# A change to a kernel

A Trainium2 kernel in raw Bass. Each change is traced through the code before it is run; then its result is given, and at the end why.

## The inputs

From the reference program:

~~~python
D_MODEL = 1024
BATCH = 1
SEQ = 256
DEPTH = 2
HG_HEADS = 4
HG_DIM = 128
HG_WIDTH = HG_HEADS * HG_DIM
HG_CHUNK = 64
AT_HEADS = 4
AT_DIM = 64
AT_WIDTH = AT_HEADS * AT_DIM
MOBA_BLOCK = 256
MOBA_TOPK = 3
MOBA_QBLOCK = 64
REL_BUCKETS = 32
REL_MAX_DIST = 1024
CV_GROUPS = 4
CV_WIDTH = CV_GROUPS * 64
CV_KERNEL = 3
D_MIX = HG_WIDTH + AT_WIDTH + CV_WIDTH
D_IN = 4 * HG_WIDTH + 3 * AT_WIDTH + 3 * CV_WIDTH
D_FF = 2816
EPS = 1e-6
kernel_name = 'hybrid_hgrn2_moba_shortconv'
_drawn_inputs = setup_inputs
def setup_inputs(seed: int = 0) -> dict:
    key = jax.random.key(seed)
    ks = jax.random.split(key, 16)
    f32 = jnp.float32
    def nrm(k, shape, fan_in):
        return jax.random.normal(k, shape, f32) * (fan_in ** -0.5)
    return {
        'x': jax.random.normal(ks[0], (BATCH, SEQ, D_MODEL), f32),
        'norm_w': 1.0 + 0.05 * jax.random.normal(ks[1], (DEPTH, 6, D_MODEL), f32),
        'ffn1_wg': nrm(ks[2], (DEPTH, D_MODEL, D_FF), D_MODEL),
        'ffn1_wu': nrm(ks[3], (DEPTH, D_MODEL, D_FF), D_MODEL),
        'ffn1_wd': nrm(ks[4], (DEPTH, D_FF, D_MODEL), D_FF),
        'mix_w_in': nrm(ks[5], (DEPTH, D_MODEL, D_IN), D_MODEL),
        'mix_w_out': nrm(ks[6], (DEPTH, D_MIX, D_MODEL), D_MIX),
        'hg_lb': jax.random.normal(ks[7], (DEPTH, HG_WIDTH), f32),
        'hg_norm_w': 1.0 + 0.05 * jax.random.normal(ks[8], (DEPTH, HG_DIM), f32),
        'conv_w': nrm(ks[9], (DEPTH, CV_KERNEL, CV_WIDTH), CV_KERNEL),
        'ffn2_wg': nrm(ks[10], (DEPTH, D_MODEL, D_FF), D_MODEL),
        'ffn2_wu': nrm(ks[11], (DEPTH, D_MODEL, D_FF), D_MODEL),
        'ffn2_wd': nrm(ks[12], (DEPTH, D_FF, D_MODEL), D_FF),
        'rel_bias': 0.5 * jax.random.normal(ks[13], (REL_BUCKETS, AT_HEADS), f32),
    }
def setup_inputs(seed=0):
    import zlib
    import numpy as np
    out = dict(_drawn_inputs(seed))
    spreads = {}
    factors = {}
    for name, (base, spread) in spreads.items():
        noise = np.random.default_rng([zlib.crc32(name.encode()), seed]).standard_normal(out[name].shape)
        drawn = base * np.exp(spread * noise) if base else spread * noise
        out[name] = __import__('jax').numpy.asarray(drawn.astype(out[name].dtype))
    for name, factor in factors.items():
        out[name] = (out[name] * factor).astype(out[name].dtype)
    return out
~~~

## The kernel

This version passes the check below. Parts that the changes do not touch are left out, as marked.

~~~python
from contextlib import ExitStack
import math
import concourse.bass as bass
from concourse import mybir
LAYERS, SEQ, DM, DFF = 2, 256, 1024, 2816
P = 128
TILES = SEQ // P
KT = DM // P
HG_HEADS, AT_HEADS, AT_DIM = 4, 4, 64
HG_WIDTH, AT_WIDTH, CV_WIDTH, TAPS = HG_HEADS * P, AT_HEADS * AT_DIM, 256, 3
BUCKETS, MAX_DIST = 32, 1024
EPS = 1e-6
NORMS = 6
FT = DFF // P
RING = 6
HALF = 512
FFN_UNITS = 3 * FT
W_IN_BLOCKS = {"hq": 0, "hf": 4, "hi": 8, "hg": 12, "aq": 16, "ak": 18, "av": 20, "cb": 22, "cc": 24, "ch": 26}
PAIRS = [("hf", 0), ("hf", 2), ("hq", 0), ("hq", 2), ("aq", 0), ("ak", 0), ("av", 0), ("hi", 0), ("hi", 2),
         ("hg", 0), ("hg", 2), ("cc", 0), ("ch", 0), ("cb", 0)]
TOKEN_MAJOR = ("hi", "av")
OUT_ORDER = [4, 5, 6, 7, 0, 1, 2, 3]
NPAIR = len(PAIRS)
MIX_UNITS = 2 * NPAIR + KT
UNITS = 2 * FFN_UNITS + MIX_UNITS
FFN_BASE = [0, FFN_UNITS + MIX_UNITS]
MIX_BASE = FFN_UNITS
LEAD = 5
LEVELS = [64, 32, 16, 8, 4, 2, 1]
NLV = len(LEVELS)
FIRST_LEVEL_STEP = 3
FROM = 1
MASKED = -1e30
ACT_STEPS, DVE_STEPS = 34, 266
E_MAX = 1e30
def bucket(dist):
    dist = max(dist, 0)
    exact = BUCKETS // 2
    if dist < exact:
        return dist
    return min(BUCKETS - 1, exact + int(math.log(dist / exact) / math.log(MAX_DIST / exact) * (BUCKETS - exact)))
class Count:
    def __init__(self, semaphore, *rounds):
        self.semaphore, self.rounds, self.n, self.loops = semaphore, rounds, 0, []
    def enter(self, register):
        self.loops.append((register, self.n))
    def leave(self, times):
        each = self.rounds[len(self.loops) - 1]
        _, before = self.loops.pop()
        assert self.n - before == each, (self.n - before, each)
        self.n = before + each * times
    def done(self, instruction):
        instruction.then_inc(self.semaphore, 1)
        self.n += 1
    def wait(self, engine):
        value = self.n
        for (register, _), each in zip(self.loops, self.rounds):
            value = register * each + value
        engine.wait_ge(self.semaphore, value)
def trunk(nc, x_in, norm_w, f1_wg, f1_wu, f1_wd, w_in, w_out, hg_lb, hg_nw, conv_w,
          f2_wg, f2_wu, f2_wd, rel_bias, dist_onehot, out, bias_scratch):
    f32, f32r, u32 = mybir.dt.float32, mybir.dt.float32r, mybir.dt.uint32
    ALU, ACT, AX = mybir.AluOpType, mybir.ActivationFunctionType, mybir.AxisListType
    ffn_w = [(f1_wg, f1_wu, f1_wd), (f2_wg, f2_wu, f2_wd)]
    with ExitStack() as ctx:
        def sb(name, shape, dt=f32):
            return ctx.enter_context(nc.sbuf_tensor(name, shape, dt))
        def sem(name):
            return ctx.enter_context(nc.semaphore(name))
# ... lines 70 to 81 left out
        bias = sb("bias", [P, AT_HEADS, 2 * P])
        relb = sb("relb", [BUCKETS, AT_HEADS])
        onehot = sb("onehot", [BUCKETS, 3 * P])
# ... lines 85 to 90 left out
        lb = sb("lb", [P, 2 * HG_HEADS])
        cw = sb("cw", [P, TAPS * 2])
        hnw = sb("hnw", [P, 1])
        eps_c = sb("eps_c", [P, 1])
        st = sb("st", [P, TILES, 8])
        spare = sb("spare", [P, 4])
        Q = sb("Q", [P, HG_HEADS, SEQ])
        B = sb("B", [P, HG_HEADS, SEQ])
        K = sb("K", [P, HG_HEADS, SEQ])
        D = sb("D", [P, HG_HEADS, SEQ])
        KL = sb("KL", [P, HG_HEADS, SEQ])
        QL = sb("QL", [P, HALF])
        S = sb("S", [P, HG_HEADS * TILES, P])
        S10 = sb("S10", [P, HG_HEADS, P])
        V = sb("V", [P, TILES, HG_WIDTH])
        G = sb("G", [P, HG_HEADS, SEQ])
        AQ = sb("AQ", [P, 2, SEQ])
        KZ = sb("KZ", [P, AT_HEADS, SEQ])
        AV = sb("AV", [P, TILES, AT_WIDTH])
        PA = sb("PA", [P, AT_HEADS, P])
        PB = sb("PB", [P, AT_HEADS, SEQ])
        PTA = sb("PTA", [P, AT_HEADS, P])
        PTB = sb("PTB", [P, 2, AT_HEADS, P])
        C = sb("C", [P, 2, SEQ])
        U = sb("U", [P, 2, SEQ + 2])
        Y = sb("Y", [P, 2, SEQ])
# ... lines 117 to 120 left out
        flat = lambda t: t[:, :, :].rearrange("p h t -> p (h t)")
        xn = [flat(D), flat(KL)]
        tmp = [flat(Q), flat(B)]
        junk = flat(V)
        ff = [flat(K)[:, 0:HALF], flat(K)[:, HALF:2 * HALF]]
        Z = ctx.enter_context(nc.psum_tensor("Z", [P, 2, HALF], f32))
        ACC = ctx.enter_context(nc.psum_tensor("ACC", [P, 4, HALF], f32))
        AUX = ctx.enter_context(nc.psum_tensor("AUX", [P, 2, HALF], f32))
        raw_loaded = [sem(f"raw_loaded{i}") for i in range(RING)]
        hi_done, split_done, unit_used = sem("hi_done"), sem("split_done"), sem("unit_used")
        consts_loaded, x_loaded, onehot_loaded = sem("consts_loaded"), sem("x_loaded"), sem("onehot_loaded")
        nw_loaded = [sem(f"nw_loaded{i}") for i in range(3)]
        pool_chain, consts_ready, bias_ready = sem("pool_chain"), sem("consts_ready"), sem("bias_ready")
        brow_ps, brow_sb, scratch_written, hankel_loaded = (
            sem("brow_ps"), sem("brow_sb"), sem("scratch_written"), sem("hankel_loaded"))
        bias_ps, bias_sb, lb_shifted, lb_exp = sem("bias_ps"), sem("bias_sb"), sem("lb_shifted"), sem("lb_exp")
        rs_raw, xn_ready, xpose_done, xhi_done, xlo_done = (
            sem("rs_raw"), sem("xn_ready"), sem("xpose_done"), sem("xhi_done"), sem("xlo_done"))
        acc_ready, x_done = sem("acc_ready"), sem("x_done")
        e_ready, z_free, h_ready = sem("e_ready"), sem("z_free"), sem("h_ready")
        act_chain, dve_chain = sem("act_chain"), sem("dve_chain")
        z_evac, r2_ready, logf_ready = sem("z_evac"), sem("r2_ready"), sem("logf_ready")
        exponents, decays, level_in, level_ps, level_out = (
            sem("exponents"), sem("decays"), sem("level_in"), sem("level_ps"), sem("level_out"))
        qk_ps, logits, probs, pnorm, pT_ps, pT, at_ps = (
            sem("qk_ps"), sem("logits"), sem("probs"), sem("pnorm"), sem("pT_ps"), sem("pT"), sem("at_ps"))
        gate_e, gate_done, conv_in, mix_f, mix_hi, mix_lo = (
            sem("gate_e"), sem("gate_done"), sem("conv_in"), sem("mix_f"), sem("mix_hi"), sem("mix_lo"))
        o_ps, o_sq, ss_ps, o_rs, out_done = sem("o_ps"), sem("o_sq"), sem("ss_ps"), sem("o_rs"), sem("out_done")
        block = ctx.enter_context(nc.Block())
        @block.sync
        def _(sp):
            def load(layer, u, src, more=0, rounds=0, slots=1):
                if u < RING and rounds == 0:
                    sp.wait_ge(split_done, layer * (UNITS + u - RING + 1) + FROM)
                else:
                    if slots:
                        sp.wait_ge(split_done, layer * UNITS + more + (u - RING + slots) + FROM)
                sp.dma_start(raw[:, u % RING, :].rearrange("p (k n) -> p k n", n=src.shape[-1]), src)\
                  .then_inc(raw_loaded[u % RING], 16)
            def cols(w, layer, c):
                n = w.shape[2]
                return bass.AP(tensor=w.tensor, offset=sp.snap(layer * (w.shape[1] * n) + c),
                               ap=[[n, P], [P * n, KT], [1, P]])
            def rows(w, layer, r):
                n = w.shape[2]
                return bass.AP(tensor=w.tensor, offset=sp.snap(layer * (w.shape[1] * n) + r * n),
                               ap=[[n, P], [P * n, 1], [1, n]])
            with sp.Fori(0, LAYERS) as layer:
                def ffn(f):
                    wg, wu, wd = ffn_w[f]
                    base = FFN_BASE[f]
                    load(layer, base + 0, cols(wg, layer, 0))
                    load(layer, base + 1, cols(wu, layer, 0))
                    load(layer, base + 2, cols(wg, layer, P))
                    load(layer, base + 3, cols(wu, layer, P))
                    load(layer, base + 4, rows(wd, layer, 0))
                    with sp.Fori(0, (FT - 2) // 2) as j:
                        for i in range(2):
                            at = (base + 5 + 3 * i)
                            load(layer, at, cols(wg, layer, j * (2 * P) + (2 + i) * P), j * RING, 1)
                            load(layer, at + 1, cols(wu, layer, j * (2 * P) + (2 + i) * P), j * RING, 1)
                            load(layer, at + 2, rows(wd, layer, j * (2 * P) + (1 + i) * P), j * RING, 1)
                    load(layer, base + FFN_UNITS - 1, rows(wd, layer, DFF - P))
                ffn(0)
                starts = [(W_IN_BLOCKS[name] + first + c) * P for name, first in PAIRS for c in range(2)]
                starts += [kt * P for kt in OUT_ORDER] + [None]
                for i, start in enumerate(starts[:-1]):
                    load(layer, MIX_BASE + i, cols(w_in, layer, start) if i < 2 * NPAIR else rows(w_out, layer, start),
                         slots=0 if start == 0 else 2 if starts[i + 1] == 0 else 1)
                ffn(1)
            for t in range(TILES):
                sp.wait_ge(x_done, LAYERS * NORMS - TILES + t + 1 + FROM)
                sp.dma_start(out[0, t * P:(t + 1) * P, :], x[:, t, :]).then_inc(out_done, 16)
            sp.wait_ge(out_done, 16 * TILES)
        @block.gpsimd
        def _(pool):
            chained = [0]
            def link(ins):
                ins.then_inc(pool_chain, 1)
                chained[0] += 1
                pool.wait_ge(pool_chain, chained[0])
            def norm_load(i, layer):
                row = norm_w[bass.ds(layer, 1), i:i + 1, :].rearrange("a b n -> (a b) n")
                pool.dma_start(nw[:, i % 3, :], row.broadcast_to([P, DM])).then_inc(nw_loaded[i % 3], 16)
# ... lines 206 to 231 left out
            pool.affine_select(out=bias[:, :, :], in_=bias[:, :, :], compare_op=ALU.is_ge, fill=MASKED, base=P,
                               pattern=[[0, AT_HEADS], [-1, 2 * P]], channel_multiplier=1).then_inc(bias_ready, 1)
            with pool.Fori(0, LAYERS) as layer:
                for i in range(NORMS):
                    j = i - 3
                    back = layer * NORMS + 2 * (j // 2) + 2 if j >= 0 else layer * (NORMS + 2 * (j // 2) + 2)
                    pool.wait_ge(x_done if j % 2 else xn_ready, back + FROM)
                    norm_load(i, layer)
            for i in range(3):
                pool.wait_ge(nw_loaded[i], 16 * 2 * LAYERS)
        @block.scalar
        def _(act):
            chain = Count(act_chain, ACT_STEPS)
            act.dma_start(lb_raw[:, :, :], hg_lb.rearrange("l (h p) -> p l h", p=P),
                          allow_slow_non_contiguous=True).then_inc(consts_loaded, 16)
            act.dma_start(cw_all[:, :, :].rearrange("p l (w c) -> p (l w) c", c=2),
                          conv_w.rearrange("l w (c p) -> p (l w) c", p=P), allow_slow_non_contiguous=True).then_inc(consts_loaded, 16)
            act.dma_start(nw_all[:, :], hg_nw.rearrange("l p -> p l"), allow_slow_non_contiguous=True).then_inc(consts_loaded, 16)
            act.dma_start(relb[:, :], rel_bias).then_inc(onehot_loaded, 16)
            act.dma_start(onehot[:, :], dist_onehot).then_inc(onehot_loaded, 16)
            act.dma_start(x[:, :, :], x_in[0].rearrange("(t p) n -> p t n", p=P)).then_inc(x_loaded, 16)
            act.wait_ge(lb_shifted, 1)
            act.activation(lb_tmp[:, 1:3, :], lb_tmp[:, 1:3, :], ACT.Exp).then_inc(lb_exp, 1)
            act.wait_ge(x_loaded, 16)
            act.wait_ge(consts_ready, 1)
            with act.Fori(0, LAYERS) as layer:
                chain.enter(layer)
                def U_(u, more=0):
                    return layer * UNITS + more + u
                def split(u, more=0, rounds=0):
                    act.wait_ge(raw_loaded[u % RING], (layer * (UNITS // RING) + rounds + (u // RING + 1)) * 16)
                    act.wait_ge(unit_used, (layer * UNITS if u < RING else U_(u - RING + 1, more)) + FROM)
                    act.activation(wsp[:, u % RING, 0, :], raw[:, u % RING, :], ACT.Copy).then_inc(hi_done, 1)
                def inverse_rms(src, t, n):
                    chain.done(act.activation(junk, src, ACT.Square, accum_out=st[:, t, 0:1]))
                    chain.wait(act)
                    chain.done(act.activation(st[:, t, 1:2], st[:, t, 0:1], ACT.Ln, bias=eps_c[:, :], scale=1.0 / DM))
                    chain.wait(act)
                    act.activation(st[:, t, 2:3], st[:, t, 1:2], ACT.Exp, scale=-0.5).then_inc(rs_raw, 1)
                def pre(s):
                    for t in range(TILES):
                        act.wait_ge(x_done, layer * NORMS + 2 * s + (0 if s == 0 else t - 1) + FROM)
                        inverse_rms(x[:, t, :], t, s)
                    for t in range(TILES):
                        for h in range(2):
                            act.wait_ge(xpose_done, layer * 12 + 4 * s + 2 * t + h + 1)
                            act.activation(xT[:, 0, 4 * h:4 * h + 4, t * P:(t + 1) * P],
                                           AUX[:, h, :].rearrange("p (k n) -> p k n", k=4), ACT.Copy)\
                               .then_inc(xhi_done, 1)
                def post(s):
                    for t in range(TILES):
                        if t == 0:
                            act.wait_ge(acc_ready, layer * 3 + s + 1)
                        else:
                            act.wait_ge(unit_used, U_((FFN_UNITS, FFN_BASE[1], UNITS)[s]) + FROM)
                        inverse_rms(ACC[:, 2 * t:2 * t + 2, :].rearrange("p a b -> p (a b)"), t, s)
                def ffn(f):
                    base = FFN_BASE[f]
                    def gate(g, more=0):
                        used = 3 * g if g else 1
                        act.wait_ge(unit_used, U_(base + used + 1, more) + FROM)
                        act.activation(ff[g % 2][:, 0:SEQ], Z[:, g % 2, 0:SEQ], ACT.Exp, scale=-1.0)\
                           .then_inc(e_ready, 1)
                    for g in range(2):
                        gate(g)
                        for i in range(3):
                            split(base + LEAD + 3 * g + i)
                    with act.Fori(0, (FT - 4) // 2) as j:
                        for g in range(2, 4):
                            gate(g, j * RING)
                            for i in range(3):
                                split(base + LEAD + 3 * g + i, j * RING, j)
                    last = FT - 2
                    gate(last)
                    split(base + FFN_UNITS - 1)
                    if f == 0:
                        split(base + FFN_UNITS)
                    gate(last + 1)
                    if f == 0:
                        for i in range(1, LEAD):
                            split(base + FFN_UNITS + i)
                def mixer():
                    base = MIX_BASE
                    def evac(p, dst, src):
                        act.activation(dst, src, ACT.Copy).then_inc(z_evac, 1)
                    for q in range(NPAIR + KT // 2):
                        if q < NPAIR:
# ... lines 319 to 322 left out
                            if name == "hf":
                                act.activation(K[:, first:first + 2, :], two, ACT.Exp, scale=-1.0).then_inc(z_evac, 1)
                            elif name == "hq":
                                evac(q, Q[:, first:first + 2, :], two)
# ... lines 327 to 333 left out
                            elif name == "hi":
                                evac(q, V[:, :, first * P:(first + 2) * P], two)
                            elif name == "hg":
                                act.activation(G[:, first:first + 2, :], two, ACT.Exp, scale=-1.0).then_inc(gate_e, 1)
                            elif name == "cc":
                                evac(q, C[:, :, :], two)
                        if q == 1:
                            act.wait_ge(r2_ready, layer + 1)
                            for h in range(HG_HEADS):
                                act.activation(B[:, h, :], D[:, h, :], ACT.Ln, bias=lb[:, h:h + 1])\
                                   .then_inc(logf_ready, 1)
                        n = q - FIRST_LEVEL_STEP
                        if 0 <= n <= NLV:
                            act.wait_ge(exponents, layer * (NLV + 1) + n + 1)
                            if n < NLV:
                                v = flat(D).rearrange("p (g q m) -> p g q m", q=2, m=LEVELS[n])
                                chain.done(act.activation(v[:, :, 0, :], v[:, :, 0, :], ACT.Exp, scale=-1.0))
                                act.activation(v[:, :, 1, :], v[:, :, 1, :], ACT.Exp).then_inc(decays, 1)
                            else:
                                chain.done(act.activation(D[:, :, 0:P], D[:, :, 0:P], ACT.Exp, scale=-1.0))
                                act.activation(D[:, :, P:SEQ], B[:, :, P:SEQ], ACT.Exp).then_inc(decays, 1)
                        if q == 7:
                            act.wait_ge(logits, layer + 1)
                            for h in range(AT_HEADS):
                                act.activation(PA[:, h, :], PA[:, h, :], ACT.Exp, bias=snmax[:, h:h + 1],
                                               accum_out=ssum[:, h:h + 1]).then_inc(probs, 1)
                                act.activation(PB[:, h, :], PB[:, h, :], ACT.Exp, bias=snmax[:, 4 + h:5 + h],
                                               accum_out=ssum[:, 4 + h:5 + h]).then_inc(probs, 1)
                        if q == 10:
                            act.wait_ge(pT_ps, layer + 1)
# ... lines 364 to 385 left out
                        if q == NPAIR + 1:
                            act.wait_ge(mix_f, layer * 2 + 2)
                            act.activation(mixT[:, 0, 0:4, :], Q[:, :, :], ACT.Copy).then_inc(mix_hi, 1)
                for u in range(LEAD):
                    split(u)
# ... lines 391 to 399 left out
                chain.leave(LAYERS)
        @block.vector
        def _(dve):
            chain = Count(dve_chain, DVE_STEPS, 8)
            def link(ins):
                chain.done(ins)
                chain.wait(dve)
            for i, started in enumerate((split_done, xn_ready, x_done)):
                dve.memset(spare[:, i:i + 1], 0.0).then_inc(started, FROM)
            dve.wait_ge(brow_ps, 1)
            dve.tensor_copy(brow[:, :], AUX[0:AT_HEADS, 0, 0:3 * P]).then_inc(brow_sb, 1)
            dve.wait_ge(consts_loaded, 48)
            a = [lb_raw[:, l, :] for l in range(LAYERS)]
            mx, e0, e1, tot, rec, s0, s1, cum = [lb_tmp[:, i, :] for i in range(8)]
            link(dve.tensor_tensor(mx, a[0], a[1], ALU.max))
            link(dve.tensor_tensor(e0, a[0], mx, ALU.subtract))
            dve.tensor_tensor(e1, a[1], mx, ALU.subtract).then_inc(lb_shifted, 1)
            dve.wait_ge(lb_exp, 1)
            link(dve.tensor_tensor(tot, e0, e1, ALU.add))
# ... lines 419 to 425 left out
            dve.wait_ge(bias_ps, 1)
            dve.tensor_copy(bias[:, :, :].rearrange("p (a h) u -> p a (h u)", a=2), ACC[:, 0:2, :]).then_inc(bias_sb, 1)
            dve.wait_ge(consts_ready, 2)
            with dve.Fori(0, LAYERS) as layer:
                chain.enter(layer)
                def U_(u, more=0):
                    return layer * UNITS + more + u
                def split(u, more=0):
                    dve.wait_ge(hi_done, U_(u + 1, more))
                    dve.tensor_tensor(wsp[:, u % RING, 1, :], raw[:, u % RING, :],
                                      wsp[:, u % RING, 0, :].bitcast(f32), ALU.subtract).then_inc(split_done, 1)
                def refine(t, n, factor):
                    dve.wait_ge(rs_raw, layer * 12 + n + 1)
                    v, y = st[:, t, 3:4], st[:, t, 2:3]
                    link(dve.tensor_scalar(v, st[:, t, 0:1], 1.0 / DM, EPS, ALU.mult, ALU.add))
                    link(dve.scalar_tensor_tensor(st[:, t, 4:5], v, y, y, ALU.mult, ALU.mult))
                    link(dve.tensor_scalar(st[:, t, 5:6], st[:, t, 4:5], -0.5 * factor, 1.5 * factor, ALU.mult, ALU.add))
                    link(dve.tensor_tensor(st[:, t, 6:7], st[:, t, 5:6], y, ALU.mult))
                    return st[:, t, 6:7]
                def weights_of(i):
                    dve.wait_ge(nw_loaded[i % 3], (layer * 2 + (i // 3 + 1)) * 16)
                    return nw[:, i % 3, :]
                def pre(s):
                    w = weights_of(2 * s)
                    for t in range(TILES):
                        r = refine(t, 4 * s + t, 1.0)
                        dve.scalar_tensor_tensor(xn[t], x[:, t, :], r, w, ALU.mult, ALU.mult).then_inc(xn_ready, 1)
                    for t in range(TILES):
                        for h in range(2):
                            dve.wait_ge(xhi_done, layer * 12 + 4 * s + 2 * t + h + 1)
                            at = slice(t * P, (t + 1) * P)
                            dve.tensor_tensor(xT[:, 1, 4 * h:4 * h + 4, at],
                                              AUX[:, h, :].rearrange("p (k n) -> p k n", k=4),
                                              xT[:, 0, 4 * h:4 * h + 4, at].bitcast(f32), ALU.subtract)\
                               .then_inc(xlo_done, 1)
                def post(s, factor):
                    w = weights_of(2 * s + 1)
                    for t in range(TILES):
                        r = refine(t, 4 * s + 2 + t, factor)
                        link(dve.scalar_tensor_tensor(tmp[t], ACC[:, 2 * t:2 * t + 2, :].rearrange("p a b -> p (a b)"),
                                                      r, w, ALU.mult, ALU.mult))
                        dve.tensor_tensor(x[:, t, :], x[:, t, :], tmp[t], ALU.add).then_inc(x_done, 1)
                def ffn(f):
                    base = FFN_BASE[f]
                    def hidden(g, more=0, rounds=0):
                        dve.wait_ge(e_ready, layer * (2 * FT) + rounds + (FT * f + g + 1))
                        e, h = ff[g % 2][:, 0:SEQ], ff[g % 2][:, SEQ:2 * SEQ]
                        link(dve.tensor_scalar(e, e, 1.0, None, ALU.add))
                        link(dve.reciprocal(e, e))
                        link(dve.tensor_tensor(e, Z[:, g % 2, 0:SEQ], e, ALU.mult))
                        chain.done(dve.tensor_tensor(h, Z[:, g % 2, SEQ:2 * SEQ], e, ALU.mult))
                        chain.wait(dve)
                        if g >= 2:
                            dve.wait_ge(unit_used, U_(base + 4 + 3 * (g - 2) + 1, more) + FROM)
                        dve.tensor_copy(hT[:, g % 2, 0, :], h).then_inc(z_free, 1)
                        dve.wait_ge(z_free, layer * (2 * FT) + rounds + (FT * f + g + 1))
                        dve.tensor_tensor(hT[:, g % 2, 1, :], h, hT[:, g % 2, 0, :].bitcast(f32), ALU.subtract)\
                           .then_inc(h_ready, 1)
                    for g in range(2):
                        hidden(g)
                        for i in range(3):
                            split(base + LEAD + 3 * g + i)
                    with dve.Fori(0, (FT - 4) // 2) as j:
                        chain.enter(j)
                        for g in range(2, 4):
                            hidden(g, j * RING, j * 2)
                            for i in range(3):
                                split(base + LEAD + 3 * g + i, j * RING)
                        chain.leave((FT - 4) // 2)
                    last = FT - 2
                    hidden(last)
                    split(base + FFN_UNITS - 1)
                    if f == 0:
                        split(base + FFN_UNITS)
                    hidden(last + 1)
                    if f == 0:
                        for i in range(1, LEAD):
                            split(base + FFN_UNITS + i)
                def mixer():
# ... lines 505 to 507 left out
                    for q in range(NPAIR + KT // 2):
                        if q == 1:
                            dve.wait_ge(z_evac, layer * 10 + 2)
                            link(dve.tensor_scalar(flat(D), flat(K), E_MAX, 1.0, ALU.min, ALU.add))
                            link(dve.reciprocal(flat(B), flat(D)))
                            for h in range(HG_HEADS):
                                ins = dve.tensor_scalar(D[:, h, :], B[:, h, :], lb[:, HG_HEADS + h:HG_HEADS + h + 1],
                                                        None, ALU.mult)
                                if h < HG_HEADS - 1:
                                    chain.done(ins)
                            ins.then_inc(r2_ready, 1)
                            dve.wait_ge(r2_ready, layer + 1)
                            link(dve.scalar_tensor_tensor(flat(K), flat(K), E_MAX, flat(D), ALU.min, ALU.mult))
                        if q == 2:
                            dve.wait_ge(logf_ready, layer * HG_HEADS + HG_HEADS)
                            link(dve.tensor_tensor_scan(flat(B), keep[:, :, :].rearrange("p g t -> p (g t)"), flat(B),
                                                        0.0, ALU.mult, ALU.add))
                        n = q - FIRST_LEVEL_STEP
                        if 1 <= n <= NLV:
                            dve.wait_ge(level_in, layer * (NLV + 1) + n)
                        if 0 <= n < NLV:
# ... lines 529 to 531 left out
                            dve.tensor_tensor(o, v, v[:, :, m - 1:m].broadcast_to([P, 512 // m, 2 * m]),
                                              ALU.subtract).then_inc(exponents, 1)
                        if n == NLV:
                            dve.tensor_tensor(D[:, :, 0:P], B[:, :, 0:P],
# ... lines 536 to 575 left out
                        if q == 6:
# ... lines 577 to 586 left out
                            link(dve.reduce_max(smax[:, 4:8], PB[:, :, :], AX.X))
                            dve.tensor_scalar(snmax[:, :], smax[:, :], -1.0, None, ALU.mult).then_inc(logits, 1)
                        if q == 8:
                            dve.wait_ge(probs, layer * 8 + 8)
# ... lines 591 to 593 left out
                            dve.tensor_tensor(PB[:, :, :], PB[:, :, :], srec[:, 4:8].rearrange(
                                "p (h a) -> p h a", a=1).broadcast_to([P, 4, SEQ]), ALU.mult).then_inc(pnorm, 1)
                        if q < NPAIR and PAIRS[q][0] == "hg":
                            i = PAIRS[q][1]
                            dve.wait_ge(gate_e, layer * 2 + i // 2 + 1)
                            part = G[:, i:i + 2, :]
                            link(dve.tensor_scalar(part, part, 1.0, None, ALU.add))
                            link(dve.reciprocal(part, part))
                            dve.tensor_tensor(part, z_of(q), part, ALU.mult).then_inc(gate_done, 1)
                        if q == 12:
                            dve.wait_ge(mix_hi, layer * 3 + 1)
                            dve.tensor_tensor(mixT[:, 1, 4:6, :], AUX[:, 1, :].rearrange("p (a t) -> p a t", a=2),
                                              mixT[:, 0, 4:6, :].bitcast(f32), ALU.subtract).then_inc(mix_lo, 1)
                            dve.wait_ge(z_evac, layer * 10 + 10)
                            dve.wait_ge(unit_used, U_(base + 2 * q + 2) + FROM)
                            dve.tensor_tensor(U[:, :, 2:], z_of(q), C[:, :, :], ALU.mult).then_inc(conv_in, 1)
                            dve.wait_ge(conv_in, layer + 1)
                            tap = lambda i, c_: cw[:, 2 * i + c_:2 * i + c_ + 1]
                            for c_ in range(2):
                                chain.done(dve.tensor_scalar(Y[:, c_, :], U[:, c_, 2:], tap(2, c_), None, ALU.mult))
                            for i in (1, 0):
                                chain.wait(dve)
                                for c_ in range(2):
                                    chain.done(dve.scalar_tensor_tensor(Y[:, c_, :], U[:, c_, i:i + SEQ], tap(i, c_),
# ... lines 618 to 651 left out
        @block.tensor
        def _(pe):
            pe.wait_ge(onehot_loaded, 32)
            pe.matmul(AUX[0:AT_HEADS, 0, 0:3 * P], relb[:, :], onehot[:, :], start=True, stop=True).then_inc(brow_ps, 1)
            pe.wait_ge(hankel_loaded, 16)
            pe.wait_ge(consts_ready, 2)
            for a in range(2):
                if a:
                    ins.then_inc(unit_used, FROM)
                ins = pe.matmul(ACC[:, a, :], flip[:, :], S[:, 4 * a:4 * a + 4, :].rearrange("p g t -> p (g t)"),
                                start=True, stop=True)
            ins.then_inc(bias_ps, 1)
            PRODUCTS = ((0, 0), (0, 1), (1, 0))
            with pe.Fori(0, LAYERS) as layer:
                def U_(u, more=0):
                    return layer * UNITS + more + u
                def feature_major(dst, u, more=0):
                    pe.wait_ge(split_done, U_(u + 1, more) + FROM)
                    for k in range(KT):
                        for a, b in PRODUCTS:
                            ins = pe.matmul(dst, wsp[:, u % RING, a, k * P:(k + 1) * P], xT[:, b, k, :],
                                            start=(k == 0 and a + b == 0), stop=(k == KT - 1 and a == 1))
                    ins.then_inc(unit_used, 1)
                def token_major(dst, u):
                    pe.wait_ge(split_done, U_(u + 2) + FROM)
                    s = u % RING
                    for t in range(TILES):
# ... lines 679 to 696 left out
                def pre(s):
                    for t in range(TILES):
                        pe.wait_ge(xn_ready, layer * NORMS + 2 * s + t + 1 + FROM)
                        for h in range(2):
                            if t:
                                pe.wait_ge(xlo_done, layer * 12 + 4 * s + h + 1)
                            for k in range(4):
                                ins = pe.transpose(AUX[:, h, k * P:(k + 1) * P],
                                                   xn[t][:, (4 * h + k) * P:(4 * h + k + 1) * P], ident[:, :])
                            ins.then_inc(xpose_done, 1)
                    pe.wait_ge(xlo_done, layer * 12 + 4 * s + 4)
                def ffn(f):
                    base = FFN_BASE[f]
                    def gate_up(g, more=0, rounds=0):
                        u = base + (3 * g - 1 if g else 0)
                        if g >= 2:
                            pe.wait_ge(z_free, layer * (2 * FT) + rounds + (FT * f + g - 1))
                        feature_major(Z[:, g % 2, 0:SEQ], u, more)
                        feature_major(Z[:, g % 2, SEQ:2 * SEQ], u + 1, more)
                    def down_of(g, more=0, rounds=0, first=False, last=False):
                        pe.wait_ge(h_ready, layer * (2 * FT) + rounds + (FT * f + g + 1))
                        down(hT[:, g % 2], base + (4 + 3 * g if g < FT - 1 else FFN_UNITS - 1), first, last, more)
                    gate_up(0)
                    gate_up(1)
                    down_of(0, first=True)
                    with pe.Fori(0, (FT - 2) // 2) as j:
                        for g in range(2, 4):
                            gate_up(g, j * RING, j * 2)
                            down_of(g - 1, j * RING, j * 2)
                    down_of(FT - 1, last=True)
# ... lines 727 to 812 left out
INPUTS = ["x", "norm_w", "ffn1_wg", "ffn1_wu", "ffn1_wd", "mix_w_in", "mix_w_out", "hg_lb", "hg_norm_w", "conv_w",
          "ffn2_wg", "ffn2_wu", "ffn2_wd", "rel_bias"]
def kernel(**inputs):
# ... lines 816 to 823 left out
    args = [nc.dram_tensor(n, a.shape, f32, kind="ExternalInput").ap() for n, a in arrays.items()]
    out = nc.dram_tensor("out_0", (1, SEQ, DM), f32, kind="ExternalOutput").ap()
    scratch = nc.dram_tensor("bias_scratch", (AT_HEADS, 3 * P), f32, kind="Internal").ap()
# ... lines 827 to 830 left out
~~~

## The check

Each version is built for the chip and then run in the instruction-level simulator with its race detector on. The run must end, and the outputs must be finite and agree with the reference within bounds. A version can fail by a data race, a semaphore race, a deadlock, NaN or inf, wrong values, a read of memory that it has not written, or a refusal by the build. The simulator fills memory that was never written with NaN and refuses most reads of bytes that still belong to an earlier tile.

## Change 1, to the kernel above

~~~diff
--- before.py
+++ after.py
@@ -31,8 +31,8 @@
 FIRST_LEVEL_STEP = 3
 FROM = 1
 MASKED = -1e30
-ACT_STEPS, DVE_STEPS = 34, 266
-E_MAX = 1e30
+ACT_STEPS, DVE_STEPS = 17, 246
+E_MAX = 2.0 ** 60
 def bucket(dist):
     dist = max(dist, 0)
     exact = BUCKETS // 2
@@ -59,7 +59,7 @@
         engine.wait_ge(self.semaphore, value)
 def trunk(nc, x_in, norm_w, f1_wg, f1_wu, f1_wd, w_in, w_out, hg_lb, hg_nw, conv_w,
           f2_wg, f2_wu, f2_wd, rel_bias, dist_onehot, out, bias_scratch):
-    f32, f32r, u32 = mybir.dt.float32, mybir.dt.float32r, mybir.dt.uint32
+    f32, f32r, u32, i32 = mybir.dt.float32, mybir.dt.float32r, mybir.dt.uint32, mybir.dt.int32
     ALU, ACT, AX = mybir.AluOpType, mybir.ActivationFunctionType, mybir.AxisListType
     ffn_w = [(f1_wg, f1_wu, f1_wd), (f2_wg, f2_wu, f2_wd)]
     with ExitStack() as ctx:
@@ -121,7 +121,7 @@
         flat = lambda t: t[:, :, :].rearrange("p h t -> p (h t)")
         xn = [flat(D), flat(KL)]
         tmp = [flat(Q), flat(B)]
-        junk = flat(V)
+        junk = [flat(V), flat(G)]
         ff = [flat(K)[:, 0:HALF], flat(K)[:, HALF:2 * HALF]]
         Z = ctx.enter_context(nc.psum_tensor("Z", [P, 2, HALF], f32))
         ACC = ctx.enter_context(nc.psum_tensor("ACC", [P, 4, HALF], f32))
@@ -134,18 +134,18 @@
         brow_ps, brow_sb, scratch_written, hankel_loaded = (
             sem("brow_ps"), sem("brow_sb"), sem("scratch_written"), sem("hankel_loaded"))
         bias_ps, bias_sb, lb_shifted, lb_exp = sem("bias_ps"), sem("bias_sb"), sem("lb_shifted"), sem("lb_exp")
-        rs_raw, xn_ready, xpose_done, xhi_done, xlo_done = (
-            sem("rs_raw"), sem("xn_ready"), sem("xpose_done"), sem("xhi_done"), sem("xlo_done"))
+        sq_ready, xn_ready, xpose_done, xhi_done, xlo_done = (
+            sem("sq_ready"), sem("xn_ready"), sem("xpose_done"), sem("xhi_done"), sem("xlo_done"))
         acc_ready, x_done = sem("acc_ready"), sem("x_done")
-        e_ready, z_free, h_ready = sem("e_ready"), sem("z_free"), sem("h_ready")
+        tanh_ready, z_free, h_ready = sem("tanh_ready"), sem("z_free"), sem("h_ready")
         act_chain, dve_chain = sem("act_chain"), sem("dve_chain")
-        z_evac, r2_ready, logf_ready = sem("z_evac"), sem("r2_ready"), sem("logf_ready")
+        z_evac, e_clamped, logs_ready = sem("z_evac"), sem("e_clamped"), sem("logs_ready")
         exponents, decays, level_in, level_ps, level_out = (
             sem("exponents"), sem("decays"), sem("level_in"), sem("level_ps"), sem("level_out"))
         qk_ps, logits, probs, pnorm, pT_ps, pT, at_ps = (
             sem("qk_ps"), sem("logits"), sem("probs"), sem("pnorm"), sem("pT_ps"), sem("pT"), sem("at_ps"))
-        gate_e, gate_done, conv_in, mix_f, mix_hi, mix_lo = (
-            sem("gate_e"), sem("gate_done"), sem("conv_in"), sem("mix_f"), sem("mix_hi"), sem("mix_lo"))
+        gate_e, gate_clamped, gate_sigmoid, gate_done, conv_in, mix_f, mix_hi, mix_lo = (
+            sem("gate_e"), sem("gate_clamped"), sem("gate_sigmoid"), sem("gate_done"), sem("conv_in"), sem("mix_f"), sem("mix_hi"), sem("mix_lo"))
         o_ps, o_sq, ss_ps, o_rs, out_done = sem("o_ps"), sem("o_sq"), sem("ss_ps"), sem("o_rs"), sem("out_done")
         block = ctx.enter_context(nc.Block())
         @block.sync
@@ -166,6 +166,8 @@
                 n = w.shape[2]
                 return bass.AP(tensor=w.tensor, offset=sp.snap(layer * (w.shape[1] * n) + r * n),
                                ap=[[n, P], [P * n, 1], [1, n]])
+            sp.dma_start(onehot[:, :], dist_onehot).then_inc(onehot_loaded, 16)
+            sp.dma_start(relb[:, :], rel_bias).then_inc(onehot_loaded, 16)
             with sp.Fori(0, LAYERS) as layer:
                 def ffn(f):
                     wg, wu, wd = ffn_w[f]
@@ -242,14 +244,12 @@
         @block.scalar
         def _(act):
             chain = Count(act_chain, ACT_STEPS)
+            act.dma_start(x[:, :, :], x_in[0].rearrange("(t p) n -> p t n", p=P)).then_inc(x_loaded, 16)
             act.dma_start(lb_raw[:, :, :], hg_lb.rearrange("l (h p) -> p l h", p=P),
                           allow_slow_non_contiguous=True).then_inc(consts_loaded, 16)
             act.dma_start(cw_all[:, :, :].rearrange("p l (w c) -> p (l w) c", c=2),
                           conv_w.rearrange("l w (c p) -> p (l w) c", p=P), allow_slow_non_contiguous=True).then_inc(consts_loaded, 16)
             act.dma_start(nw_all[:, :], hg_nw.rearrange("l p -> p l"), allow_slow_non_contiguous=True).then_inc(consts_loaded, 16)
-            act.dma_start(relb[:, :], rel_bias).then_inc(onehot_loaded, 16)
-            act.dma_start(onehot[:, :], dist_onehot).then_inc(onehot_loaded, 16)
-            act.dma_start(x[:, :, :], x_in[0].rearrange("(t p) n -> p t n", p=P)).then_inc(x_loaded, 16)
             act.wait_ge(lb_shifted, 1)
             act.activation(lb_tmp[:, 1:3, :], lb_tmp[:, 1:3, :], ACT.Exp).then_inc(lb_exp, 1)
             act.wait_ge(x_loaded, 16)
@@ -262,16 +262,12 @@
                     act.wait_ge(raw_loaded[u % RING], (layer * (UNITS // RING) + rounds + (u // RING + 1)) * 16)
                     act.wait_ge(unit_used, (layer * UNITS if u < RING else U_(u - RING + 1, more)) + FROM)
                     act.activation(wsp[:, u % RING, 0, :], raw[:, u % RING, :], ACT.Copy).then_inc(hi_done, 1)
-                def inverse_rms(src, t, n):
-                    chain.done(act.activation(junk, src, ACT.Square, accum_out=st[:, t, 0:1]))
-                    chain.wait(act)
-                    chain.done(act.activation(st[:, t, 1:2], st[:, t, 0:1], ACT.Ln, bias=eps_c[:, :], scale=1.0 / DM))
-                    chain.wait(act)
-                    act.activation(st[:, t, 2:3], st[:, t, 1:2], ACT.Exp, scale=-0.5).then_inc(rs_raw, 1)
+                def squares(src, t):
+                    act.activation(junk[t], src, ACT.Square, accum_out=st[:, t, 0:1]).then_inc(sq_ready, 1)
                 def pre(s):
                     for t in range(TILES):
                         act.wait_ge(x_done, layer * NORMS + 2 * s + (0 if s == 0 else t - 1) + FROM)
-                        inverse_rms(x[:, t, :], t, s)
+                        squares(x[:, t, :], t)
                     for t in range(TILES):
                         for h in range(2):
                             act.wait_ge(xpose_done, layer * 12 + 4 * s + 2 * t + h + 1)
@@ -284,14 +280,14 @@
                             act.wait_ge(acc_ready, layer * 3 + s + 1)
                         else:
                             act.wait_ge(unit_used, U_((FFN_UNITS, FFN_BASE[1], UNITS)[s]) + FROM)
-                        inverse_rms(ACC[:, 2 * t:2 * t + 2, :].rearrange("p a b -> p (a b)"), t, s)
+                        squares(ACC[:, 2 * t:2 * t + 2, :].rearrange("p a b -> p (a b)"), t)
                 def ffn(f):
                     base = FFN_BASE[f]
                     def gate(g, more=0):
                         used = 3 * g if g else 1
                         act.wait_ge(unit_used, U_(base + used + 1, more) + FROM)
-                        act.activation(ff[g % 2][:, 0:SEQ], Z[:, g % 2, 0:SEQ], ACT.Exp, scale=-1.0)\
-                           .then_inc(e_ready, 1)
+                        act.activation(ff[g % 2][:, 0:SEQ], Z[:, g % 2, 0:SEQ], ACT.Tanh, scale=0.5)\
+                           .then_inc(tanh_ready, 1)
                     for g in range(2):
                         gate(g)
                         for i in range(3):
@@ -334,14 +330,22 @@
                             elif name == "hi":
                                 evac(q, V[:, :, first * P:(first + 2) * P], two)
                             elif name == "hg":
-                                act.activation(G[:, first:first + 2, :], two, ACT.Exp, scale=-1.0).then_inc(gate_e, 1)
+                                part = G[:, first:first + 2, :]
+                                act.activation(part, two, ACT.Exp, scale=-1.0).then_inc(gate_e, 1)
+                                act.wait_ge(gate_clamped, layer * 2 + first // 2 + 1)
+                                chain.done(act.activation(part, part, ACT.Ln, bias=1.0))
+                                chain.wait(act)
+                                act.activation(part, part, ACT.Exp, scale=-1.0).then_inc(gate_sigmoid, 1)
                             elif name == "cc":
                                 evac(q, C[:, :, :], two)
                         if q == 1:
-                            act.wait_ge(r2_ready, layer + 1)
+                            act.wait_ge(e_clamped, layer + 1)
+                            chain.done(act.activation(flat(D), flat(K), ACT.Ln, bias=1.0))
                             for h in range(HG_HEADS):
-                                act.activation(B[:, h, :], D[:, h, :], ACT.Ln, bias=lb[:, h:h + 1])\
-                                   .then_inc(logf_ready, 1)
+                                chain.done(act.activation(B[:, h, :], K[:, h, :], ACT.Ln, bias=1.0,
+                                                          scale=lb[:, h:h + 1]))
+                            chain.wait(act)
+                            act.activation(flat(KL), flat(D), ACT.Exp, scale=-1.0).then_inc(logs_ready, 1)
                         n = q - FIRST_LEVEL_STEP
                         if 0 <= n <= NLV:
                             act.wait_ge(exponents, layer * (NLV + 1) + n + 1)
@@ -400,7 +404,7 @@
                 chain.leave(LAYERS)
         @block.vector
         def _(dve):
-            chain = Count(dve_chain, DVE_STEPS, 8)
+            chain = Count(dve_chain, DVE_STEPS, 4)
             def link(ins):
                 chain.done(ins)
                 chain.wait(dve)
@@ -434,21 +438,26 @@
                     dve.wait_ge(hi_done, U_(u + 1, more))
                     dve.tensor_tensor(wsp[:, u % RING, 1, :], raw[:, u % RING, :],
                                       wsp[:, u % RING, 0, :].bitcast(f32), ALU.subtract).then_inc(split_done, 1)
-                def refine(t, n, factor):
-                    dve.wait_ge(rs_raw, layer * 12 + n + 1)
-                    v, y = st[:, t, 3:4], st[:, t, 2:3]
+                def inverse_rms(t, n, factor):
+                    dve.wait_ge(sq_ready, layer * 12 + n + 1)
+                    v, half, y, q_ = (st[:, t, i:i + 1] for i in range(1, 5))
                     link(dve.tensor_scalar(v, st[:, t, 0:1], 1.0 / DM, EPS, ALU.mult, ALU.add))
-                    link(dve.scalar_tensor_tensor(st[:, t, 4:5], v, y, y, ALU.mult, ALU.mult))
-                    link(dve.tensor_scalar(st[:, t, 5:6], st[:, t, 4:5], -0.5 * factor, 1.5 * factor, ALU.mult, ALU.add))
-                    link(dve.tensor_tensor(st[:, t, 6:7], st[:, t, 5:6], y, ALU.mult))
-                    return st[:, t, 6:7]
+                    link(dve.tensor_scalar(half.bitcast(i32), v.bitcast(i32), 1, None, ALU.logical_shift_right))
+                    link(dve.tensor_scalar(y.bitcast(i32), half.bitcast(i32), -1.0, float(0x5F3759DF), ALU.mult, ALU.add))
+                    c = 1.0
+                    for _ in range(3):
+                        link(dve.scalar_tensor_tensor(q_, y, v, y, ALU.mult, ALU.mult))
+                        link(dve.scalar_tensor_tensor(y, q_, 3.0 * c * c, y, ALU.subtract, ALU.mult))
+                        c = -2.0 * c ** 3
+                    link(dve.tensor_scalar(y, y, factor / c, None, ALU.mult))
+                    return y
                 def weights_of(i):
                     dve.wait_ge(nw_loaded[i % 3], (layer * 2 + (i // 3 + 1)) * 16)
                     return nw[:, i % 3, :]
                 def pre(s):
                     w = weights_of(2 * s)
                     for t in range(TILES):
-                        r = refine(t, 4 * s + t, 1.0)
+                        r = inverse_rms(t, 4 * s + t, 1.0)
                         dve.scalar_tensor_tensor(xn[t], x[:, t, :], r, w, ALU.mult, ALU.mult).then_inc(xn_ready, 1)
                     for t in range(TILES):
                         for h in range(2):
@@ -461,20 +470,17 @@
                 def post(s, factor):
                     w = weights_of(2 * s + 1)
                     for t in range(TILES):
-                        r = refine(t, 4 * s + 2 + t, factor)
+                        r = inverse_rms(t, 4 * s + 2 + t, factor)
                         link(dve.scalar_tensor_tensor(tmp[t], ACC[:, 2 * t:2 * t + 2, :].rearrange("p a b -> p (a b)"),
                                                       r, w, ALU.mult, ALU.mult))
                         dve.tensor_tensor(x[:, t, :], x[:, t, :], tmp[t], ALU.add).then_inc(x_done, 1)
                 def ffn(f):
                     base = FFN_BASE[f]
                     def hidden(g, more=0, rounds=0):
-                        dve.wait_ge(e_ready, layer * (2 * FT) + rounds + (FT * f + g + 1))
+                        dve.wait_ge(tanh_ready, layer * (2 * FT) + rounds + (FT * f + g + 1))
                         e, h = ff[g % 2][:, 0:SEQ], ff[g % 2][:, SEQ:2 * SEQ]
-                        link(dve.tensor_scalar(e, e, 1.0, None, ALU.add))
-                        link(dve.reciprocal(e, e))
-                        link(dve.tensor_tensor(e, Z[:, g % 2, 0:SEQ], e, ALU.mult))
-                        chain.done(dve.tensor_tensor(h, Z[:, g % 2, SEQ:2 * SEQ], e, ALU.mult))
-                        chain.wait(dve)
+                        link(dve.scalar_tensor_tensor(e, e, 1.0, Z[:, g % 2, 0:SEQ], ALU.add, ALU.mult))
+                        link(dve.scalar_tensor_tensor(h, e, 0.5, Z[:, g % 2, SEQ:2 * SEQ], ALU.mult, ALU.mult))
                         if g >= 2:
                             dve.wait_ge(unit_used, U_(base + 4 + 3 * (g - 2) + 1, more) + FROM)
                         dve.tensor_copy(hT[:, g % 2, 0, :], h).then_inc(z_free, 1)
@@ -508,20 +514,21 @@
                     for q in range(NPAIR + KT // 2):
                         if q == 1:
                             dve.wait_ge(z_evac, layer * 10 + 2)
-                            link(dve.tensor_scalar(flat(D), flat(K), E_MAX, 1.0, ALU.min, ALU.add))
-                            link(dve.reciprocal(flat(B), flat(D)))
+                            dve.tensor_scalar(flat(K), flat(K), E_MAX, None, ALU.min).then_inc(e_clamped, 1)
+                        if q == 2:
+                            dve.wait_ge(logs_ready, layer + 1)
+                            chain.done(dve.tensor_tensor(flat(B), flat(B), flat(D), ALU.subtract))
+                            link(dve.tensor_tensor(flat(K), flat(K), flat(KL), ALU.mult))
                             for h in range(HG_HEADS):
-                                ins = dve.tensor_scalar(D[:, h, :], B[:, h, :], lb[:, HG_HEADS + h:HG_HEADS + h + 1],
-                                                        None, ALU.mult)
-                                if h < HG_HEADS - 1:
-                                    chain.done(ins)
-                            ins.then_inc(r2_ready, 1)
-                            dve.wait_ge(r2_ready, layer + 1)
-                            link(dve.scalar_tensor_tensor(flat(K), flat(K), E_MAX, flat(D), ALU.min, ALU.mult))
-                        if q == 2:
-                            dve.wait_ge(logf_ready, layer * HG_HEADS + HG_HEADS)
+                                chain.done(dve.tensor_scalar(K[:, h, :], K[:, h, :], lb[:, HG_HEADS + h:HG_HEADS + h + 1],
+                                                             None, ALU.mult))
                             link(dve.tensor_tensor_scan(flat(B), keep[:, :, :].rearrange("p g t -> p (g t)"), flat(B),
                                                         0.0, ALU.mult, ALU.add))
+                        if q < NPAIR and PAIRS[q][0] == "hg":
+                            i = PAIRS[q][1]
+                            part = G[:, i:i + 2, :]
+                            dve.wait_ge(gate_e, layer * 2 + i // 2 + 1)
+                            dve.tensor_scalar(part, part, E_MAX, None, ALU.min).then_inc(gate_clamped, 1)
                         n = q - FIRST_LEVEL_STEP
                         if 1 <= n <= NLV:
                             dve.wait_ge(level_in, layer * (NLV + 1) + n)
@@ -594,11 +601,7 @@
                             dve.tensor_tensor(PB[:, :, :], PB[:, :, :], srec[:, 4:8].rearrange(
                                 "p (h a) -> p h a", a=1).broadcast_to([P, 4, SEQ]), ALU.mult).then_inc(pnorm, 1)
                         if q < NPAIR and PAIRS[q][0] == "hg":
-                            i = PAIRS[q][1]
-                            dve.wait_ge(gate_e, layer * 2 + i // 2 + 1)
-                            part = G[:, i:i + 2, :]
-                            link(dve.tensor_scalar(part, part, 1.0, None, ALU.add))
-                            link(dve.reciprocal(part, part))
+                            dve.wait_ge(gate_sigmoid, layer * 2 + i // 2 + 1)
                             dve.tensor_tensor(part, z_of(q), part, ALU.mult).then_inc(gate_done, 1)
                         if q == 12:
                             dve.wait_ge(mix_hi, layer * 3 + 1)
@@ -652,12 +655,13 @@
         @block.tensor
         def _(pe):
             pe.wait_ge(onehot_loaded, 32)
-            pe.matmul(AUX[0:AT_HEADS, 0, 0:3 * P], relb[:, :], onehot[:, :], start=True, stop=True).then_inc(brow_ps, 1)
+            pe.matmul(AUX[0:AT_HEADS, 0, 0:P], relb[:, :], onehot[:, 0:P], start=True, stop=True)\
+              .then_inc(unit_used, FROM)
+            pe.matmul(AUX[0:AT_HEADS, 0, P:3 * P], relb[:, :], onehot[:, P:3 * P], start=True, stop=True)\
+              .then_inc(brow_ps, 1)
             pe.wait_ge(hankel_loaded, 16)
             pe.wait_ge(consts_ready, 2)
             for a in range(2):
-                if a:
-                    ins.then_inc(unit_used, FROM)
                 ins = pe.matmul(ACC[:, a, :], flip[:, :], S[:, 4 * a:4 * a + 4, :].rearrange("p g t -> p (g t)"),
                                 start=True, stop=True)
             ins.then_inc(bias_ps, 1)
~~~

### Trace

1. The hunks in order.
 - Constants: ACT_STEPS 17, DVE_STEPS 246, E_MAX 2^60; `i32` is added.
 - `junk` becomes [V, G].
 - Semaphores: `sq_ready`, `tanh_ready`, `e_clamped`, `logs_ready`, `gate_clamped` and `gate_sigmoid` are new; four old ones go.
 - Startup DMAs: onehot and relb move to SP, and x goes first on ACT.
 - ACT: only Square remains per norm; Tanh replaces Exp in the FFN; the gate and forget paths use Ln and Exp; B, D and KL are written at q 1.
 - DVE: the inner round becomes 4; bit-trick inverse root on `st` columns 1 to 4; new `hidden`; mixer q 1, q 2 and the hg blocks change.
 - PE: the startup matmul is split in two in AUX bank 0, and the `unit_used` FROM increment moves to the first half.

2. ACT steps. The old norms gave 2 × 12 = 24 and the levels n = 0..7 gave 8, so the unprinted lines hold 34 − 32 = 2. Now: levels 8, hg 2, q 1 gives 1 + 4 = 5, unprinted 2. The total is 17, the constant.

3. DVE steps. Old: refine 48, post 6, hidden 4 × 44 = 176, q 1 gives 6, q 2 gives 1, hg 4, a sum of 241, so 25 are unprinted. New: `inverse_rms` has 3 + 6 + 1 = 10 links, × 12 = 120; post 6; hidden 2 × 44 = 88; q 2 has 1 + 1 + 4 + 1 = 7. 221 + 25 = 246. The inner loop has two g of two links each: 4. The asserts in `leave` hold.

4. `sq_ready`: ACT issues pre t 0, 1, then post t 0, 1, for three s: 12 per layer, and DVE waits `layer * 12 + n + 1` with n = 4s+t or 4s+2+t. Can the second Square overtake the first? The Trainium skill's PSUM page calls the ScalarE queue strict FIFO, and both increments come from that queue.

5. `junk` hazards. Post t 0 writes V, then the next pre t 0 writes V: that pre waits `x_done` at 2s − 1 + FROM, which follows DVE's wait on post t 0's `sq_ready`. Pre t 1 waits for both. For s = 0 the wait is `layer * NORMS + FROM`, covering the whole previous layer. Does G still have a reader when post(1) t 1 overwrites it? It waits `unit_used` at FFN_BASE[1], meaning all w_out units are used; these need `mixT`, made after the gated output. The exact line that reads G is left out. V and G are 1024 wide each, matching DM.

6. Inverse root arithmetic. The logical shift runs on i32 views; the Vector operands page has shifts exact in raw-bit mode. Then −half + 0x5F3759DF in fp32 rounds at about 64 units of a bit pattern, about 1e-5 relative, harmless for a seed. The Newton step with y = c·r: q = c²vr², (q − 3c²)·c·r = −2c³ times the Newton value. c runs 1, −2, 16, −8192, and `factor / c` undoes it. Three steps take about 3.5e-2 past fp32 precision. Each op is linked, so the same-engine reads are covered. v is at least EPS, so no zero. Columns 1 to 4 lie within 8; column 0 is Square's alone, and the next Square on that t comes after DVE's later `x_done` or PE work.

7. `hidden`. tanh(z/2): e = (t + 1)·z, h = 0.5·e·up, which is silu(z)·up. Each instruction has one PSUM input, as VectorE requires. Overwriting h at g while the subtraction of g − 2 still reads it? `tanh_ready(g)` follows gate_up(g), which PE issues after down_of(g − 2), which waited `h_ready(g − 2)`. For g = 2: down_of(0) precedes gate_up(2). In the loop the order gate_up(g), down_of(g − 1) keeps this; last g = 21 likewise. Tanh's overwrite of e at g + 2 follows PE's `z_free` wait. The bank wait in `gate` still covers both halves: g = 0 needs 2 units, g needs 3g + 1.

8. Mixer q 1. ACT's two hf Exps raise `z_evac` to layer·10 + 2; DVE clamps K and raises `e_clamped`; ACT writes D = ln(1+e) and B[h] = ln(1+lb·e), waits its chain, then writes KL = 1/(1+e) and raises `logs_ready`. Thus `logs_ready` stands for D, B and KL. f = lb + (1−lb)/(1+e) = (1+lb·e)/(1+e), so B − D is log f, and (1−lb)·e·KL is 1 − f: right. Clamped e at 2^60 keeps Ln finite. Prior holders: D and KL were xn, read by PE before `xpose_done`, on which ACT waited; B was tmp[1], read before `x_done`.

9. Is lb complete before ACT reads it as `scale`? Its writer is left out. Old `link` calls stood before `r2_ready`; now only the clamp stands before `e_clamped`. If DVE writes lb earlier in its queue, that queue is FIFO, and the skill's Vector page says a next op, if it is held, starts only when the pipe has emptied, with a warning that this does not protect same-engine reads. Here the reader is on another engine, released by a later instruction's completion. The old D writes for h 0 to 2 were released to ACT by h 3's `r2_ready` in just that way. No failure shows in print.

10. Mixer q 2. B subtract and K·KL are followed by a link; four K scalings and the scan end in one link that waits for all. The scan reads B after the first link. At q 3 the exponents overwrite D, whose ACT readers ended before `logs_ready`.

11. hg, q = 9 and 10. ACT: Exp, `gate_e`, wait `gate_clamped`, Ln, chain wait, Exp, `gate_sigmoid`, and only then the exponents wait for n = 6. DVE: clamp first, then exponents 6. A deadlock? ACT's old order also finished evacuating pair 9 before decays 6, so PE's pair 9 cannot need decays 6. DVE's q 8 needs probs from ACT q 7 and decays 5 from ACT q 8, both earlier. Whether PE's pair 9 waits on DVE work printed out of view in q 9 cannot be read. For q 10, ACT passes n = 6 with exponents already issued, and the same order repeats. No cycle in the printed lines.

12. The later hg block reuses `part` and, if no line between rebinds it, `i` from the earlier block of the same q. The lines between are partly left out; the visible ones rebind neither.

13. Startup. The split matmuls write columns 0:128 and 128:384 of one bank; the second `start` clears bits, not data, per the PSUM page, so the first result stays. `brow_ps` is on the later one, and matmuls complete in order. `unit_used` gets FROM once, only sooner: ACT can begin writing wsp earlier, after `consts_ready`; no printed startup line uses wsp. `onehot_loaded` still needs 32, both DMAs.

14. Weighing: counts, algebra and orderings agree. The riskiest new access is Square's write of G, closed by `act.wait_ge(x_done, ...)` in pre and the `unit_used` wait in post. Remaining doubt lies in unprinted lines: the lb writer, and `i` between the hg blocks. The forecast is a pass.

Verdict before the run: it passes the check (chance of passing: 83 in 100).

### Result

The version passed the check.

## Why change 1 passed

A near version deadlocked:

~~~text
DeadlockException: Deadlock detected!
simulate(): machine quiescent with 7 timeline(s) still parked — deadlock:
  Core 0: ACT waits for DVE, DVE waits for ACT.
  The program has branches, so an instruction said to be still to come may never run.
  Core 0: ACT is stuck at I-1088 (Activation, kernel.py:336): gate_clamped (Sem154) is 0 and must be >= 1. DVE I-2193 (TensorScalarPtr, kernel.py:602) would add 1, but comes 11 instructions after I-2174, where DVE is stuck; 1 more instruction would add to it.
[cut]
~~~

From that version to this one:

~~~diff
--- before.py
+++ after.py
@@ -525,4 +525,9 @@
                             link(dve.tensor_tensor_scan(flat(B), keep[:, :, :].rearrange("p g t -> p (g t)"), flat(B),
                                                         0.0, ALU.mult, ALU.add))
+                        if q < NPAIR and PAIRS[q][0] == "hg":
+                            i = PAIRS[q][1]
+                            part = G[:, i:i + 2, :]
+                            dve.wait_ge(gate_e, layer * 2 + i // 2 + 1)
+                            dve.tensor_scalar(part, part, E_MAX, None, ALU.min).then_inc(gate_clamped, 1)
                         n = q - FIRST_LEVEL_STEP
                         if 1 <= n <= NLV:
@@ -597,8 +602,4 @@
                                 "p (h a) -> p h a", a=1).broadcast_to([P, 4, SEQ]), ALU.mult).then_inc(pnorm, 1)
                         if q < NPAIR and PAIRS[q][0] == "hg":
-                            i = PAIRS[q][1]
-                            dve.wait_ge(gate_e, layer * 2 + i // 2 + 1)
-                            part = G[:, i:i + 2, :]
-                            dve.tensor_scalar(part, part, E_MAX, None, ALU.min).then_inc(gate_clamped, 1)
                             dve.wait_ge(gate_sigmoid, layer * 2 + i // 2 + 1)
                             dve.tensor_tensor(part, z_of(q), part, ALU.mult).then_inc(gate_done, 1)
~~~

The place most easily broken is the gate handshake at q 9, the first `hg` pair. ACT raises `gate_e`, then sits at `act.wait_ge(gate_clamped, layer * 2 + first // 2 + 1)` before it reaches the level block of the same q. Its queue is in order, so the decays for n = 6 cannot be issued until DVE has clamped.

In the passing version DVE runs `dve.tensor_scalar(part, part, E_MAX, None, ALU.min).then_inc(gate_clamped, 1)` ahead of its level block. It needs only `gate_e`, which ACT has already raised.

The near version kept the clamp in the later `hg` block, behind the level work. Its message shows ACT stuck with `gate_clamped` at 0, and the clamp I-2193 coming 11 instructions after I-2174, where DVE is stuck. The printed message does not say which semaphore holds DVE. Likely it is a wait for work that ACT issues only after the gate; that line is left out. Moving the clamp, with its `gate_e` wait and the lines that set `i` and `part`, above the level block is all that the diff changes.

The deciding rule comes from the code and the message: two in-order queues must not each place the other's needed increment behind their own wait.

On a chip. No chip run of this version is shown, and a pass in the simulator leaves that open.

The trace in hindsight. The forecast was right. Step 11 decided it: "DVE: clamp first, then exponents 6", ahead of ACT's level work. Step 14 named Square's write of G as the riskiest access, while the near version broke at the gate clamp.

Step 3 is false: "25 are unprinted". Seven of those 25 stand in print, six `chain.done` calls in the tap code at q 12 and one link on `reduce_max` at q 6, so 18 are unprinted; the totals 221 + 25 = 246 still hold.

Steps 9, 11 and 12 rested partly on left-out lines: the writer of lb, DVE's decays wait and pair 9, and `i` and `part`. For the simulated run the pass shows that none of these led to a failure.

To carry over. When one engine gains a round trip to another in the middle of its queue, check that the answering instruction stands, on the other queue, before any wait that needs work the first engine issues after the round trip.
